# A change to a kernel

A Trainium2 kernel in raw Bass. Each change is traced through the code before it is run; then its result is given, and at the end why.

## The inputs

From the reference program:

~~~python
D_MODEL = 1024
BATCH = 1
SEQ = 512
DEPTH = 2
BLOCK_Q = 128
EPS = 1e-6
NEG_INF = -1e30
ROPE_THETA = 10000.0
MLA_HEADS = 8
MLA_Q_RANK = 256
MLA_KV_RANK = 128
MLA_NOPE = 64
MLA_ROPE = 32
MLA_QK = MLA_NOPE + MLA_ROPE
MLA_V = 64
SB_HEADS = 8
SB_DIM = 64
SB_WIDTH = SB_HEADS * SB_DIM
FOX_HEADS = 16
FOX_DIM = 64
FOX_WIDTH = FOX_HEADS * FOX_DIM
D_FF = ((8 * D_MODEL // 3 + 255) // 256) * 256
EVEN_IN = MLA_Q_RANK + MLA_KV_RANK + MLA_ROPE + 3 * SB_WIDTH
EVEN_OUT = MLA_HEADS * MLA_V + SB_WIDTH
ODD_IN = 3 * FOX_WIDTH + FOX_HEADS
ODD_OUT = FOX_WIDTH
DEPTH_2 = 1
N_MEM = 256
MLSTM_HEADS = 4
MLSTM_HEAD_DIM = D_MODEL // MLSTM_HEADS
MLSTM_DIM = MLSTM_HEADS * MLSTM_HEAD_DIM
MLSTM_CHUNK = 128
CONV_WIDTH = 4
SGU_GROUPS = 8
SGU_GROUP_DIM = D_MODEL // SGU_GROUPS
SGU_DIM = SGU_GROUPS * SGU_GROUP_DIM
SGU_CHUNK = 128
N_BRANCH = 2
IN_WIDTHS = (2 * MLSTM_DIM, MLSTM_DIM, MLSTM_DIM, MLSTM_HEADS, MLSTM_HEADS, SGU_DIM, SGU_DIM, N_BRANCH * D_MODEL)
def setup_inputs(seed=0):
    out = dict(first_inputs(seed))
    for name, value in second_inputs(seed + 1).items():
        if name != "x":
            out[name + "_2"] = value
    return out
def setup_inputs(seed=0):
    import zlib
    import numpy as np
    out = dict(_drawn_inputs(seed))
    spreads = {}
    factors = {'l0_mla_q_a_norm': 3.482,
     'l0_mla_q_norm': 2.677,
     'l0_mla_k_norm': 2.927,
     'norm_mix_g_2': 4.083,
     'b_gate_2': 8.0,
     'conv_b_2': 35.214,
     'mh_norm_g_2': 8.0,
     'sgu_norm_g_2': 5.923,
     'b_s_2': 5.2,
     'norm_x_g_2': 8.0,
     'norm_mem_g_2': 8.0,
     'norm_moe_g_2': 3.078,
     'b_rg_2': 29.988,
     'b_re_2': 19.912,
     'norm_f_g_2': 7.947}
    for name, (base, spread) in spreads.items():
        noise = np.random.default_rng([zlib.crc32(name.encode()), seed]).standard_normal(out[name].shape)
        drawn = base * np.exp(spread * noise) if base else spread * noise
        out[name] = __import__('jax').numpy.asarray(drawn.astype(out[name].dtype))
    for name, factor in factors.items():
        out[name] = (out[name] * factor).astype(out[name].dtype)
    return out
~~~

## The kernel

This version passes the check below. Parts that the changes do not touch are left out, as marked.

~~~python
from contextlib import ExitStack
import numpy as np
import concourse.bass as bass
from concourse import mybir
F32 = mybir.dt.float32
I32 = mybir.dt.int32
F32R = mybir.dt.float32r
U32 = mybir.dt.uint32
ALU = mybir.AluOpType
ACT = mybir.ActivationFunctionType
AX = mybir.AxisListType.X
P = 128
S = 512
NT = S // P
D = 1024
KD = D // P
# ... lines 17 to 20 left out
SLOT = 4096
NS = 3
PIECE = 2048
# ... lines 24 to 28 left out
QK = NOPE + RO
MH = 8
# ... lines 31 to 41 left out
G8 = 8
NE = 32
# ... lines 44 to 50 stand in the diff
        self.h, self.l, self.high_f = high, low, high.bitcast(F32)
    def __getitem__(self, at):
        return Pair(self.h[at], self.l[at])
class Chain:
    def __init__(self, eng, sem):
        self.eng, self.sem, self.n = eng, sem, 0
    def mark(self, ins):
        self.n += 1
        ins.then_inc(self.sem, 1)
# ... lines 60 to 68 left out
def kernel_body(nc, I, out):
# ... lines 70 to 72 left out
    def sb(name, shape, dt=F32):
        return ctx.enter_context(nc.sbuf_tensor(name, shape, dt))
    def sem(name):
        return ctx.enter_context(nc.semaphore(name))
    with ctx:
        def sb_twice(name, shape):
            plain = sb(name, shape)
            at = nc.sbuf_base - 4 * int(np.prod(shape[1:]))
            return plain, nc.alloc_sbuf_tensor_at(name + "_parts", shape, F32R, offset=at)
        ident = sb("ident", [P, P])
# ... lines 83 to 85 left out
        rank1 = sb("rank1", [P, P])
# ... lines 87 to 90 left out
        eidx = sb("eidx", [P, NE])
# ... lines 92 to 114 left out
        actT, actR = sb_twice("actT", [P, KD, S])
# ... lines 116 to 120 left out
        def area(base, off, *shape, dt=F32):
            n = int(np.prod(shape))
            assert base + off + n <= free, (off, n, free - base)
            at = (base + off, n, dt == F32R)
            if at not in placed:
                placed[at] = nc.alloc_sbuf_tensor_at(f"area{len(placed)}", [P, n], dt, offset=arena + 4 * (base + off))
            v = placed[at][:, :]
            if len(shape) == 2:
                v = v.rearrange("p (a b) -> p a b", b=shape[1])
            if len(shape) == 3:
                v = v.rearrange("p (a b c) -> p a b c", b=shape[1], c=shape[2])
            return v
# ... lines 133 to 139 left out
        def moe(off, *shape):
            return area(NS * SLOT + NMB * 2 * MP, off, *shape)
        ps = ctx.enter_context(nc.psum_tensor("ps", [P, NBANK, BANK], F32))
# ... lines 143 to 169 left out
        s_pt, s_pe = sem("s_pt"), sem("s_pe")
# ... lines 171 to 179 stand in the diff
        q_ms, q_mr, q_dg, q_mt, q_mh = (sem(n) for n in ("q_ms", "q_mr", "q_dg", "q_mt", "q_mh"))
        l_ws, l_me = sem("l_ws"), sem("l_me")
        b_sc, b_t1, b_sp, b_m1, b_w, b_m2 = (sem(n) for n in ("b_sc", "b_t1", "b_sp", "b_m1", "b_w", "b_m2"))
# ... lines 183 to 196 stand in the diff
            counts[s.name] = b + n
# ... lines 198 to 206 left out
        class Weights:
            def __init__(self, loads, kt, n, runs, last=True):
# ... lines 209 to 217 left out
                for i, (k0, k1) in enumerate(self.cuts):
                    b = len(pieces) % 2
                    used = (mm, self.m0 + runs) if last and i == len(self.cuts) - 1 else (pu, use(pu, 1) + 1)
# ... lines 221 to 223 left out
            def product(self, pe, operands, dst, free, need=None, mid=None):
                for i, (k0, k1) in enumerate(self.cuts):
                    pe.wait_ge(w_lo, self.at + i + 1)
# ... lines 227 to 244 left out
        def high(eng, p):
# ... lines 246 to 251 left out
            else:
                eng.activation(w.h, raw, ACT.Copy).then_inc(w_hi, 1)
        def low(dve, p):
            raw, _, w, _ = pieces[p]
            dve.wait_ge(w_hi, p + 1)
            dve.tensor_tensor(w.l, raw, w.high_f, ALU.subtract).then_inc(w_lo, 1)
# ... lines 258 to 288 left out
        class Groups:
# ... lines 290 to 302 left out
            def wait_free(self, eng, g):
                if self.held[g]:
                    other, at = self.held[g]
                    if other.freed[at][0]:
                        eng.wait_ge(*other.freed[at])
# ... lines 308 to 313 left out
        class Norm:
# ... lines 315 to 322 left out
            def chunk_act(self, act, k):
# ... lines 324 to 327 left out
                act.activation(low_x.h[:, k, :], xT[:, k, :], ACT.Copy, scale=self.g(k)).then_inc(n_hi, 1)
# ... lines 329 to 368 left out
        def norm_stage(src, dst, gain, tiles, buf, early=None):
# ... lines 370 to 474 left out
        def take_act(act, src, dst, scale=1.0):
# ... lines 476 to 478 left out
        def plain_stage(jobs, gr, norm, norm_job, norm_g, split, meet=True):
            order = [job for job, _, _, _ in jobs]
# ... lines 481 to 518 left out
        def out_stage(src, wts, gain, row=True, before=None, ready=None):
# ... lines 520 to 526 left out
            first = jobs[0].w.at
# ... lines 528 to 578 left out
        def product_stage(oT, need, first, wts, gain, row=True):
# ... lines 580 to 608 left out
        def ffn(norm, before, wg, wu, wd, gain, row=True):
# ... lines 610 to 618 left out
            for c0, c1 in runs:
# ... lines 620 to 628 left out
                for h in range(2):
                    for a, b in ((k0, mid), (mid, k1)):
                        jobs.append((Cols(gr, g, gu[:, a - k0:, :], S,
                                          [(kpc(wd[a * P:b * P, h * 512:h * 512 + 512]), 0)], kt=b - a,
                                          more=b < k1, past=a > k0), "down" if b == k1 else "more", (h, a)))
# ... lines 634 to 720 left out
        class Attention:
# ... lines 722 to 833 left out
            def dve(self, dve, ch, v):
                units, mlstm, length = self.units, self.mlstm, self.length
                last = 4 <= v < units + 4 and len(self.vb) > 1
# ... lines 837 to 1059 left out
        def angles_dve(dve, ch):
# ... lines 1061 to 1065 left out
            magic = 1.5 * 2.0 ** 23
# ... lines 1067 to 1106 left out
        if on(1):
# ... lines 1108 to 1182 left out
            def l0_act(act, ch):
# ... lines 1184 to 1225 left out
                for n in range(2 * NT):
# ... lines 1227 to 1230 left out
                    dst = head_sq[:, n % 2, 0:MH * QK] if n < NT else (
# ... lines 1232 to 1383 left out
            Pb2, PT2, T1 = work(3072, 4, 512), work(5120, 2, 512), work(6144, 4, 512)
# ... lines 1385 to 1420 left out
            def sb_copy(act, u):
                if 0 <= u < U0:
# ... lines 1423 to 1426 left out
                    act.activation(PT2[:, u % 2, 0:L], ps[:, 5, 0:L], ACT.Copy).then_inc(b_pe, 1)
# ... lines 1428 to 1435 left out
            def sb_less(dve, ch, u, scanned):
                if 0 <= u < U0:
                    p = Pb2[:, u % 4, 0:causal(u)]
                    ch.wait(scanned)
                    dve.tensor_tensor(p, sb_bank(u), p, ALU.subtract).then_inc(b_w, 1)
# ... lines 1441 to 1512 left out
        nothing = maskz[:, 0:256].rearrange("p (o c) -> p o c", o=1).to_broadcast([P, 4, 256])
# ... lines 1514 to 1520 stand in the diff
            FW = 65
            PAIR = 4 * NT * FW
            fox_qk = work(A0, KD * PAIR).rearrange("p (a w b t c) -> p a w b t c", a=KD, w=2, b=2, t=NT)
# ... lines 1524 to 1560 left out
            def fp_act(act, ch):
                n = 0
                fsp.start(act)
                for job, R, j in qk_jobs:
# ... lines 1565 to 1567 left out
                    for t in range(NT):
# ... lines 1569 to 1572 left out
                        act.activation(head_rows(R, t, j), job.src(t).rearrange("p (a b c) -> p a b c", b=2, c=64),
                                       ACT.Copy, scale=rx[:, t:t + 1]).then_inc(ea, 1)
# ... lines 1575 to 1636 left out
            def fp_po(po, ch):
# ... lines 1638 to 1640 left out
                for which, R in enumerate((FQr, FKr)):
# ... lines 1642 to 1644 left out
                    po.tensor_tensor(s_, s_, nhalf[:, :].to_broadcast([P, nn]), ALU.pow).then_inc(rsd, 1)
# ... lines 1646 to 1658 left out
            first, to = [], 2 * PIECE * (1 - len(pieces) % 2)
# ... lines 1660 to 1667 left out
        if on(5):
# ... lines 1669 to 1938 left out
            def mg_dve(dve, ch):
# ... lines 1940 to 1944 left out
                def finish(n, j, t):
                    kind, half, bcol = spec[j][1:]
# ... lines 1947 to 2009 left out
            def mg_po(po, ch):
                po.wait_ge(q_rd, 1)
                ch(po.tensor_scalar(st[:, 0:16], st[:, 0:16], 1.0 / DH, EPS, ALU.mult, ALU.add))
                po.tensor_tensor(st[:, 0:16], st[:, 0:16], nhalf[:, :].to_broadcast([P, 16]), ALU.pow).then_inc(q_rt, 1)
# ... lines 2014 to 2017 left out
                po.tensor_tensor(ss[:, 0:4], ss[:, 0:4], nhalf[:, :].to_broadcast([P, 4]), ALU.pow).then_inc(q_vr, 1)
# ... lines 2019 to 2023 left out
                po.tensor_tensor(ss[:, 4:6], ss[:, 4:6], nhalf[:, :].to_broadcast([P, 2]), ALU.pow).then_inc(q_mr, 1)
# ... lines 2025 to 2028 left out
        if on(6):
# ... lines 2030 to 2058 left out
            first, to = [], 2 * PIECE * (1 - len(pieces) % 2)
# ... lines 2060 to 2066 left out
        if on(7):
            NR, NPB = 5, 4
            PB = NR * SLOT
# ... lines 2070 to 2092 stand in the diff
            ROW = early_work(1808, NT, NE)
            T32 = early_work(1936, 2 * NT, NE)
            LT = early_work(2192, S)
# ... lines 2096 to 2098 left out
            extra = early_work(2752, NE)
            before_e = early_work(2784, NE)
            shift = early_work(2816, NE)
            row0 = early_work(2848, NE)
# ... lines 2103 to 2110 stand in the diff
            gt = Groups(8, "X")
            for g in range(8):
                gt.freed[g] = norm.freed if g == 1 else (None, 0)
            m_lt, m_lg, m_as, m_rk, m_e1, m_e2 = (sem(n) for n in ("m_lt", "m_lg", "m_as", "m_rk", "m_e1", "m_e2"))
            m_xt, m_id, m_is, m_fin, m_sel = (sem(n) for n in ("m_xt", "m_id", "m_is", "m_fin", "m_sel"))
# ... lines 2116 to 2121 stand in the diff
            def first_of(dve, ch, oh, vals, m, n, tmpv):
                ch(dve.tensor_reduce(m, vals, AX, ALU.max))
                ch(dve.tensor_tensor(oh, vals, b3(m, n), ALU.is_equal))
                ch(dve.tensor_tensor(oh, oh, desc[:, NE - n:NE].rearrange("p (o c) -> p o c", o=1
                                                                          ).to_broadcast([P, NT, n]), ALU.mult))
                ch(dve.tensor_reduce(tmpv, oh, AX, ALU.max))
# ... lines 2128 to 2152 stand in the diff
                        to = ps[:, 2 + 2 * (t % 3) + c, j * P:j * P + P]
                        pe.matmul(to, low_x.h[:, 4 * c + j, t * P:t * P + P], identR[:, :], start=True, stop=False)
                        m = pe.matmul(to, low_x.l[:, 4 * c + j, t * P:t * P + P], identR[:, :], start=False, stop=True)
                m.then_inc(m_xt, 1)
            def router_pe(pe):
# ... lines 2158 to 2179 left out
                wide = P + NE
                pe.matmul(ps[:, 0, 0:wide], tri[:, :], flat, start=True, stop=False)
                for d in range(1, NT + 1):
                    m = pe.matmul(ps[:, 0, NE * d:wide], ones[:, :], flat[:, 0:wide - NE * d], start=False, stop=(d == NT))
# ... lines 2184 to 2190 stand in the diff
                                      start=(t == 0), stop=(t == NT - 1))
                    m.then_inc(m_fr, 1)
                turn_rows(pe, 0)
            def first_rows_act(act):
                for c in range(2):
                    act.wait_ge(m_fr, c + 1)
                    act.activation(XR[0][:, c * 512:c * 512 + 512], ps[:, 2 + c, :], ACT.Copy).then_inc(m_fe, 1)
            def router_act(act, ch):
                act.activation(identR[:, :], ident[:, :], ACT.Copy).then_inc(m_id, 1)
# ... lines 2200 to 2212 left out
                act.activation(s1[:, 5, :], s1[:, 5, :], ACT.Exp).then_inc(m_e2, 1)
            def router_dve(dve, ch):
                norm.sums_dve(dve, gt, 1)
# ... lines 2216 to 2222 stand in the diff
                    ch.mark(dve.scalar_tensor_tensor(out=LG[:, t, :],
# ... lines 2224 to 2229 left out
                T1 = T32[:, 0:NT, :]
# ... lines 2231 to 2241 left out
                first_of(dve, ch, A2[:, NT:2 * NT, :], T1, m2, NE, w_)
                dve.tensor_tensor(As[:, 0:NT, :], A2[:, 0:NT, :], A2[:, NT:2 * NT, :], ALU.add).then_inc(m_as, 1)
                dve.tensor_tensor(s1[:, 5, :], m2, m1, ALU.subtract).then_inc(m_e1, 1)
# ... lines 2245 to 2265 stand in the diff
                for k in range(2):
# ... lines 2267 to 2274 left out
                ch(dve.tensor_scalar(s1[:, 7, :], s1[:, 5, :], 1.0, None, ALU.add))
                ch(dve.tensor_tensor(s1[:, 6, :], s1[:, 6, :], s1[:, 7, :], ALU.mult))
                ch(dve.reciprocal(gate[:, 0, :], s1[:, 6, :]))
# ... lines 2278 to 2284 stand in the diff
                                     ALU.is_lt))
                ch(dve.tensor_reduce(val[0:1, 1:1 + NOVER], h1, AX, ALU.add))
                ch(dve.tensor_scalar(val[0:1, 1:1 + NOVER], val[0:1, 1:1 + NOVER], NE - 1.0, None, ALU.min))
                dve.tensor_copy(ft[0:1, :], val[0:1, :]).then_inc(m_done, 1)
            def ex_po(po, ch):
# ... lines 2290 to 2293 left out
                po.wait_ge(zeroed, 16 * len(blocks_to_zero))
                for k in range(2):
                    for t in range(NT):
                        po.indirect_dma_start(
                            out=xs, out_offset=bass.IndirectOffsetOnAxis(ap=rowu[:, k * NT + t:k * NT + t + 1], axis=0),
                            in_=xn[:, t, :], in_offset=None).then_inc(m_sc, 16)
# ... lines 2300 to 2306 stand in the diff
                    act.wait_ge(x_use, p - NPB + 1)
                act.activation(w.h, raw, ACT.Copy).then_inc(x_hi, 1)
            def split_low(dve, p):
# ... lines 2310 to 2408 stand in the diff
                    for q in range(NOVER):
                        nest.enter_context(eng.If(n_over > q))
# ... lines 2411 to 2534 stand in the diff
            fsq = area(0, 8 * D, D)
            y = area(0, 9 * D, NT, D)
# ... lines 2537 to 2556 left out
            def fin_dve(dve, ch):
# ... lines 2558 to 2561 left out
                for t in range(NT):
                    for k in range(2):
# ... lines 2564 to 2566 left out
                        if k == 0:
                            dve.wait_ge(tr, trf + t + 1)
                            rows = ps[:, 2 * t:2 * t + 2, :]
                        else:
                            rows = y[:, t, :].rearrange("p (b c) -> p b c", b=2)
# ... lines 2572 to 2598 left out
        def run(eng, which, chain):
            ch = Chain(eng, chain)
            met = 0
            for n, st_ in enumerate(stages):
                if which == 3:
                    for at, dst, src, s in late:
                        if at == n:
                            eng.dma_start(dst, src).then_inc(s, 16)
# ... lines 2607 to 2625 left out
        def _(sp):
            def small_rows():
                for dst, src in crows[NROW:]:
                    sp.dma_start(dst, src).then_inc(c_row, 16)
# ... lines 2630 to 2632 left out
            for c, (loads, kt, n, _) in enumerate(chunks):
                if c >= NS:
                    sp.wait_ge(w_lo, chunks[c - NS][3])
                v = ring[c % NS][:, :kt * n].rearrange("p (k c) -> p k c", c=n)
                for src, c0 in loads:
                    with nc.allow_non_contiguous_dma(reason="narrow weights: gates and router"):
                        sp.dma_start(v[:, :, c0:c0 + src.shape[2]], src).then_inc(w_full[c % NS], 16)
# ... lines 2640 to 2645 left out
                if FIRST_ZERO <= c < FIRST_ZERO + len(blocks_to_zero):
                    if c == FIRST_ZERO:
                        sp.wait_ge(c_id, 1)
# ... lines 2649 to 2651 left out
            assert len(chunks) >= FIRST_ZERO + len(blocks_to_zero)
            if on(7):
                def load(i, e):
# ... lines 2655 to 2666 stand in the diff
                sp.wait_ge(m_done, 1)
                sp.wait_ge(m_gt, 2)
# ... lines 2669 to 2687 stand in the diff
                for t in range(NT):
                    sp.wait_ge(xsd, last_x[1] + t + 1)
                    sp.dma_start(out[0, t * P:(t + 1) * P, :], y[:, t, :]).then_inc(out_s, 16)
            sp.wait_ge(out_s, 16 * NT)
# ... lines 2692 to 2715 left out
~~~

## The check

Each version is built for the chip and then run in the instruction-level simulator with its race detector on. The run must end, and the outputs must be finite and agree with the reference within bounds. A version can fail by a data race, a semaphore race, a deadlock, NaN or inf, wrong values, a read of memory that it has not written, or a refusal by the build. The simulator fills memory that was never written with NaN and refuses most reads of bytes that still belong to an earlier tile. The race detector takes semaphore waits and drains, with what follows from them, as order. Queue order serves between TensorE's matmuls and transposes, except in the row-tile case below; on another engine it does not order a compute instruction's write after an earlier compute instruction's read, whatever the distance. It also counts as data races, when nothing orders them, two engines on one PSUM bank and 32-partition quadrant, reads included; two matmuls from different row tiles of one tiling mode into one bank and quadrant; and two Pool instructions in which different Q7 cores both read or both write the same 16 partitions, the cores being counted from each operand's start partition. A wait on an engine's compute instruction covers its earlier compute instructions. Most reads of SBUF or PSUM bytes last written under another tensor's name are refused, padding included.

## Change 1, to the kernel above

~~~diff
--- before.py
+++ after.py
@@ -44,7 +44,9 @@
 NGR = 4
 EPG = NE // NGR
 EF = 512
-NOVER = 7
+BL = 64
+NOVER = 15
+NROWS = 3072
 START, END = 1, 7
 class Pair:
     def __init__(self, high, low):
@@ -171,9 +173,9 @@
         s_o, s_on = sem("s_o"), sem("s_on")
         s_nm, s_oh, s_ol = sem("s_nm"), sem("s_oh"), sem("s_ol")
         s_pr, s_pre = sem("s_pr"), sem("s_pre")
-        s_t1, s_sp, s_m1, s_w, s_m2 = sem("s_t1"), sem("s_sp"), sem("s_m1"), sem("s_w"), sem("s_m2")
+        s_t1 = sem("s_t1")
         out_s = sem("out_s")
-        f_ab, f_ln, f_sum, f_cum, f_ct = (sem(n) for n in ("f_ab", "f_ln", "f_sum", "f_cum", "f_ct"))
+        f_ab, f_ln, f_sum, f_cum = (sem(n) for n in ("f_ab", "f_ln", "f_sum", "f_cum"))
         i_in, i_ct = sem("i_in"), sem("i_ct")
         q_hs, q_rd, q_rt, q_hn = (sem(n) for n in ("q_hs", "q_rd", "q_rt", "q_hn"))
         q_vs, q_vr, q_vn, q_wt, q_wm, q_mix = (sem(n) for n in ("q_vs", "q_vr", "q_vn", "q_wt", "q_wm", "q_mix"))
@@ -183,14 +185,14 @@
         b_ex, b_pt, b_pe, b_o, b_on = (sem(n) for n in ("b_ex", "b_pt", "b_pe", "b_o", "b_on"))
         h_hi, h_rk, h_sq, h_rd, h_sum, h_inv = (sem(n) for n in ("h_hi", "h_rk", "h_sq", "h_rd", "h_sum", "h_inv"))
         m_gxh, m_gxl, m_gt = sem("m_gxh"), sem("m_gxl"), sem("m_gt")
-        m_si, m_hb, m_tr, m_hh, m_hl = sem("m_si"), sem("m_hb"), sem("m_tr"), sem("m_hh"), sem("m_hl")
+        m_si, m_hb, m_tr, m_hh = sem("m_si"), sem("m_hb"), sem("m_tr"), sem("m_hh")
         m_o, m_st = sem("m_o"), sem("m_st")
         x_hi, x_lo, x_use = sem("x_hi"), sem("x_lo"), sem("x_use")
         g_in = [sem(f"g_in{j}") for j in range(8)]
         g_use = sem("g_use")
         if on(7):
-            obuf = nc.dram_tensor("expert_rows", [(NE + NOVER) * P, D], F32, kind="Internal").ap()
-            xs = nc.dram_tensor("expert_inputs", [(NE + NOVER) * P, D], F32, kind="Internal").ap()
+            obuf = nc.dram_tensor("expert_rows", [NROWS, D], F32, kind="Internal").ap()
+            xs = nc.dram_tensor("expert_inputs", [NROWS, D], F32, kind="Internal").ap()
         counts = {}
         def use(s, n):
             b = counts.get(s.name, 0)
@@ -1514,7 +1516,7 @@
         FIRST_ZERO = 10
         blocks_to_zero = []
         if on(7):
-            blocks_to_zero = [(xs, n) for n in range(NE + NOVER)] + [(obuf, n) for n in range(NE, NE + NOVER)]
+            blocks_to_zero = [(xs, n) for n in range(NROWS // P)] + [(obuf, n) for n in range(NE * BL // P, NROWS // P)]
         if on(2):
             norm, split = ffn(norm, split, I["l0_w_gate"], I["l0_w_up"], I["l0_w_down"], G_A1, False)
         if on(3):
@@ -2070,23 +2072,24 @@
             EX = PB + NPB * 2 * PIECE
             def moe(off, *shape):
                 return area(EX, off, *shape)
-            def moe_parts(high, low, *shape):
-                return Pair(*(area(EX, off, *shape, dt=F32R) for off in (high, low)))
             def early_work(off, *shape):
                 return area(3 * SLOT, off, *shape)
             raws = ring + [area(0, i * SLOT, SLOT) for i in range(NS, NR)]
             XR = [moe(0, D), moe(D, D)]
             HS = moe(2048, 512)
             HB = moe(2560, 512)
-            HT = moe_parts(3072, 3584, 4, P)
+            HT = moe(3072, 4, P)
+            US = moe(3584, 512)
             OB = moe(4096, D)
-            s1 = early_work(3712, 16, NT)
+            s1 = early_work(3920, 16, NT)
             gate = rinv[:, :].rearrange("p (k t) -> p k t", k=2)
             identR = area(PB + 2 * 2 * PIECE, 0, P, dt=F32R)
             gfin = moe(0, D)
-            x_halves = actR[:, :, :].rearrange("p (b a) s -> p b (a s)", b=4)
-            XT = [Pair(*(x_halves[:, 2 * b + i, :].rearrange("p (k s) -> p k s", s=P) for i in range(2)))
-                  for b in range(2)]
+            def pair_of_blocks(v, i):
+                return v[:, 4 * i:4 * i + 4, :].rearrange("p a s -> p (a s)").rearrange(
+                    "p (b k c) -> p b k c", b=2, k=KD)
+            XT = [pair_of_blocks(actR, i) for i in range(2)]
+            XT_high = [pair_of_blocks(actT, i) for i in range(2)]
             LG = early_work(1024, NT, NGR + NE)
             A2 = early_work(1168, 2 * NT, NE)
             As = early_work(1424, NT + 1, NE)
@@ -2103,8 +2106,9 @@
             val = early_work(2880, 16)
             hits = early_work(2912, NOVER, NE)
             xn = area(4 * SLOT, 0, NT, D)
-            chosen = early_work(3136, NT, P)
-            first_rank = early_work(3648, NT)
+            chosen = early_work(3392, NT, P)
+            chosen_by_block = early_work(3392, 2 * NT, BL)
+            first_rank = early_work(3904, NT, 2)
             rowu = sb("rowu", [P, 2 * NT], U32)
             rw = Weights([(kpc(I["w_rg_2"][0]), 0), (kpc(I["w_re_2"][0]), NGR)], KD, P, 1)
             split.w.append(rw)
@@ -2116,6 +2120,7 @@
             m_fr, m_fe = sem("m_fr"), sem("m_fe")
             m_xn, m_row, m_done, m_sc = sem("m_xn"), sem("m_row"), sem("m_done"), sem("m_sc")
             m_xr = [sem("m_xr0"), sem("m_xr1")]
+            m_gl, m_gs, m_ul, m_us, m_dn, m_hz = (sem(n) for n in ("m_gl", "m_gs", "m_ul", "m_us", "m_dn", "m_hz"))
             w_raw = w_moe + [sem(f"w_raw{i}") for i in range(NS, NR)]
             def b3(v, n):
                 return v.rearrange("p (a o) -> p a o", o=1).to_broadcast([P, v.shape[1], n])
@@ -2128,25 +2133,23 @@
                 ch(dve.tensor_tensor(oh, oh, b3(tmpv, n), ALU.is_equal))
             order = [(0, 0), (0, 1)]
             for n in range(NE):
-                order += ([(0, 2), (1, 0), (1, 1)] if n == 0 else
-                          [(n + 1, 0), (n, 2), (n + 1, 1)] if n + 1 < NE else [(n, 2)])
+                order += [(n + 1, 0), (n + 1, 1), (n, 2)] if n + 1 < NE else [(n, 2)]
             for n in range(NE, NE + NOVER):
                 order += [(n, j) for j in range(3)]
             place_of = {m: i for i, m in enumerate(order)}
-            def pieces_of(n, j):
-                i = place_of[n, j]
-                return 2 * i, 2 * i + 1
-            def used(n, j):
-                return pieces_of(n, j)[1] + 1
+            def piece(n, j, half):
+                return 4 * n + 2 * j + half
+            def rows_of(n):
+                return n // 2 if n < NE else NE // 2 + n - NE
+            def side_of(n):
+                return n % 2 if n < NE else 0
             def raw_matrix(i):
                 return raws[i % NR].rearrange("p (k c) -> p k c", c=(EF, EF, D)[order[i][1]])
             def split_of(p):
-                w = raw_matrix(p // 2)
-                kt = w.shape[1] // 2
+                w = raw_matrix(place_of[p // 4, p % 4 // 2])
                 at = 2 * PIECE * (p % NPB)
                 h = p % 2
-                return w[:, kt * h:kt * h + kt, :], Pair(*(area(PB, at + o, kt, w.shape[2], dt=F32R)
-                                                           for o in (0, PIECE)))
+                return w[:, 4 * h:4 * h + 4, :], Pair(*(area(PB, at + o, 4, EF, dt=F32R) for o in (0, PIECE)))
             def rows_pe(pe, t):
                 for c in range(2):
                     for j in range(4):
@@ -2184,7 +2187,7 @@
                 m.then_inc(m_rk, 1)
             def first_rows_pe(pe):
                 pe.wait_ge(m_xn, NT)
-                pe.wait_ge(m_sel, NT)
+                pe.wait_ge(m_sel, 1)
                 for c in range(2):
                     for t in range(NT):
                         m = pe.matmul(ps[:, 2 + c, :], chosen[:, t, :], xn[:, t, c * 512:c * 512 + 512],
@@ -2216,7 +2219,7 @@
                 dve.wait_ge(mm, rw.m0 + 1)
                 dve.tensor_copy(LT[0:NGR + NE, :], ps[0:NGR + NE, 0, :]).then_inc(m_lt, 1)
                 ch.mark(dve.memset(As[:, NT, :], 0.0))
-                ch.mark(dve.tensor_scalar(row0, eidx[:, :], float(P), -1.0, ALU.mult, ALU.add))
+                ch.mark(dve.tensor_scalar(row0, eidx[:, :], float(BL), -1.0, ALU.mult, ALU.add))
                 dve.wait_ge(m_lg, 1)
                 norm.wait_col(dve)
                 for t in range(NT):
@@ -2245,21 +2248,25 @@
                 split_low(dve, 0)
                 dve.wait_ge(m_rk, 1)
                 RK = ps[:, 0, 0:P].rearrange("p (t e) -> p t e", t=NT)
-                ch(dve.tensor_tensor(first_rank, RK[:, :, 0], As[:, 0:NT, 0], ALU.mult))
-                for t in range(NT):
-                    dve.tensor_scalar(chosen[:, t, :], rank1[:, :], first_rank[:, t:t + 1], None,
-                                      ALU.is_equal).then_inc(m_sel, 1)
+                ch(dve.tensor_tensor(first_rank, RK[:, :, 0:2], As[:, 0:NT, 0:2], ALU.mult))
+                wide = [P, 2 * NT, BL]
+                dve.tensor_tensor(chosen_by_block,
+                                  rank1[:, 0:BL].rearrange("p (o s) -> p o s", o=1).to_broadcast(wide),
+                                  first_rank.rearrange("p t b -> p (t b)").rearrange("p (a o) -> p a o", o=1
+                                                                                    ).to_broadcast(wide),
+                                  ALU.is_equal).then_inc(m_sel, 1)
                 cnt = ps[:, 0, P:P + NE]
-                ch(dve.tensor_scalar(extra, cnt, P + 0.5, None, ALU.is_gt))
-                ch(dve.scalar_tensor_tensor(out=extra, in0=cnt, scalar=2 * P + 0.5, in1=extra, op0=ALU.is_gt, op1=ALU.add))
-                ch(dve.scalar_tensor_tensor(out=extra, in0=cnt, scalar=3 * P + 0.5, in1=extra, op0=ALU.is_gt, op1=ALU.add))
+                magic = 1.5 * 2.0 ** 23
+                ch(dve.tensor_scalar(extra, cnt, 1.0 / BL, -1.0 / BL - 0.5 + 0.5 / BL, ALU.mult, ALU.add))
+                ch(dve.tensor_scalar(extra, extra, magic, magic, ALU.add, ALU.max))
+                ch(dve.tensor_scalar(extra, extra, magic, None, ALU.subtract))
                 ch(dve.tensor_tensor_scan(before_e, ones[:, 0:NE], extra, 0.0, ALU.mult, ALU.add))
                 ch.mark(dve.tensor_tensor(ROW, RK, row0.rearrange("p (o e) -> p o e", o=1).to_broadcast([P, NT, NE]),
                                           ALU.add))
                 ch(dve.tensor_tensor(shift, before_e, extra, ALU.subtract))
                 ch(dve.tensor_tensor(shift, shift, eidx[:, :], ALU.subtract))
-                ch(dve.tensor_scalar(shift, shift, float(P), float((NE - 1) * P), ALU.mult, ALU.add))
-                ch(dve.scalar_tensor_tensor(out=T1, in0=RK, scalar=P + 0.5,
+                ch(dve.tensor_scalar(shift, shift, float(BL), float((NE - 1) * BL), ALU.mult, ALU.add))
+                ch(dve.scalar_tensor_tensor(out=T1, in0=RK, scalar=BL + 0.5,
                                             in1=shift.rearrange("p (o e) -> p o e", o=1).to_broadcast([P, NT, NE]),
                                             op0=ALU.is_gt, op1=ALU.mult))
                 ch(dve.tensor_tensor(ROW, ROW, T1, ALU.add))
@@ -2278,7 +2285,6 @@
                 ch.mark(dve.tensor_tensor(gate[:, 1, :], gate[:, 0, :], s1[:, 5, :], ALU.mult))
                 h1 = hits[0:1, :, :]
                 wide = [1, NOVER, NE]
-                ch.mark(dve.memset(val[:, 8:16], 0.0))
                 ch.mark(dve.tensor_copy(val[:, 0:1], before_e[:, NE - 1:NE]))
                 ch(dve.tensor_tensor(h1, before_e[0:1, :].rearrange("p (o c) -> p o c", o=1).to_broadcast(wide),
                                      rank1[0:1, 0:NOVER].rearrange("p (q o) -> p q o", o=1).to_broadcast(wide),
@@ -2300,7 +2306,7 @@
                     po.memset(em[:, k:k + 1], 0.0).then_inc(m_is, 1)
             def split_high(act, p):
                 raw, w = split_of(p)
-                i = p // 2
+                i = place_of[p // 4, p % 4 // 2]
                 if p % 2 == 0:
                     act.wait_ge(w_raw[i % NR], 16 * (i // NR + 1))
                 if p >= NPB:
@@ -2310,99 +2316,104 @@
                 raw, w = split_of(p)
                 dve.wait_ge(x_hi, p + 1)
                 dve.tensor_tensor(w.l, raw, w.high_f, ALU.subtract).then_inc(x_lo, 1)
-            def turn_rows(pe, n):
-                if n:
-                    pe.wait_ge(m_xr[n % 2], 16 * (n // 2 + n % 2))
+            def turn_rows(pe, m):
+                if m:
+                    pe.wait_ge(m_xr[m % 2], 16 * (m // 2 + m % 2))
                 else:
                     pe.wait_ge(m_fe, 2)
                 for half in range(2):
-                    if n:
-                        pe.wait_ge(m_gxl, 2 * (n - 1) + half + 1)
+                    if m:
+                        pe.wait_ge(m_gxl, 2 * (m - 1) + half + 1)
                     for j in range(4):
-                        m = pe.transpose(ps[:, 2 + half, j * P:j * P + P],
-                                         XR[n % 2].rearrange("p (s k) -> p k s", k=KD)[:, 4 * half + j, :], ident[:, :])
-                    m.then_inc(m_gt, 1)
-            def cols_high(act, n):
+                        t = pe.transpose(ps[:, 2 + half, j * P:j * P + P],
+                                         XR[m % 2].rearrange("p (s k) -> p k s", k=KD)[:, 4 * half + j, :], ident[:, :])
+                    t.then_inc(m_gt, 1)
+            def turned_rows(half, sides):
+                return ps[:, 2 + half, :].rearrange("p (k b s) -> p b k s", k=4, b=2)[:, 0:sides]
+            def cols_high(act, m, sides=2):
                 for half in range(2):
-                    act.wait_ge(m_gt, 2 * n + half + 1)
-                    act.activation(XT[n % 2].h[:, 4 * half:4 * half + 4, :],
-                                   ps[:, 2 + half, :].rearrange("p (k s) -> p k s", k=4), ACT.Copy).then_inc(m_gxh, 1)
-            def cols_low(dve, n):
+                    act.wait_ge(m_gt, 2 * m + half + 1)
+                    act.activation(XT[m % 2][:, 0:sides, 4 * half:4 * half + 4, 0:BL], turned_rows(half, sides),
+                                   ACT.Copy).then_inc(m_gxh, 1)
+            def cols_low(dve, m, sides=2):
                 for half in range(2):
-                    dve.wait_ge(m_gxh, 2 * n + half + 1)
-                    d = XT[n % 2][:, 4 * half:4 * half + 4, :]
-                    dve.tensor_tensor(d.l, ps[:, 2 + half, :].rearrange("p (k s) -> p k s", k=4), d.high_f,
-                                      ALU.subtract).then_inc(m_gxl, 1)
-            def three(pe, dst, a, b, first, last):
-                pe.matmul(dst, a.h, b.h, start=first, stop=False)
-                pe.matmul(dst, a.l, b.h, start=False, stop=False)
-                return pe.matmul(dst, a.h, b.l, start=False, stop=last)
+                    dve.wait_ge(m_gxh, 2 * m + half + 1)
+                    k = slice(4 * half, 4 * half + 4)
+                    dve.tensor_tensor(XT[m % 2][:, 0:sides, k, BL:P], turned_rows(half, sides),
+                                      XT_high[m % 2][:, 0:sides, k, 0:BL], ALU.subtract).then_inc(m_gxl, 1)
             def up(pe, n, j, half):
-                p = pieces_of(n, j)[half]
-                if half == 0:
-                    if j == 0:
-                        pe.wait_ge(m_gxl, 2 * n + (2 if n else 1))
-                        if n:
-                            pe.wait_ge(m_si, n)
-                    elif n:
-                        pe.wait_ge(m_hb, n)
-                if n == 0 and j == 0 and half:
-                    pe.wait_ge(m_gxl, 2)
+                if half == 0 and n:
+                    pe.wait_ge(*((m_gs, n) if j == 0 else (m_us, n)))
+                if j == 0:
+                    pe.wait_ge(m_gxl, 2 * rows_of(n) + half + 1)
+                p = piece(n, j, half)
                 pe.wait_ge(x_lo, p + 1)
-                w = split_of(p)[1]
+                x, w = XT[rows_of(n) % 2], split_of(p)[1]
                 for k in range(4):
-                    m = three(pe, ps[:, 4 + j, :], XT[n % 2][:, 4 * half + k, :], w[:, k, :],
-                              half == 0 and k == 0, half == 1 and k == 3)
+                    pe.matmul(ps[:, 4 + j, :], x[:, side_of(n), 4 * half + k, :], w.h[:, k, :],
+                              start=(half == 0 and k == 0), stop=False)
+                    m = pe.matmul(ps[:, 4 + j, :], x[:, side_of(n), 4 * half + k, :], w.l[:, k, :],
+                                  start=False, stop=(half == 1 and k == 3))
                 m.then_inc(x_use, 1)
+            def gate_low(act, n):
+                act.wait_ge(x_use, piece(n, 0, 1) + 1)
+                if n:
+                    act.wait_ge(m_hb, n)
+                act.activation(HS[0:BL, :], ps[BL:P, 4, :], ACT.Copy).then_inc(m_gl, 1)
+            def gate_sum(dve, n):
+                dve.wait_ge(m_gl, n + 1)
+                dve.tensor_tensor(HS[0:BL, :], ps[0:BL, 4, :], HS[0:BL, :], ALU.add).then_inc(m_gs, 1)
+            def silu(act, n):
+                act.wait_ge(m_gs, n + 1)
+                act.activation(HS[0:BL, :], HS[0:BL, :], ACT.Silu).then_inc(m_si, 1)
+            def up_low(act, n):
+                act.wait_ge(x_use, piece(n, 1, 1) + 1)
+                if n:
+                    act.wait_ge(m_hb, n)
+                act.activation(US[0:BL, :], ps[BL:P, 5, :], ACT.Copy).then_inc(m_ul, 1)
+            def gated(dve, n):
+                dve.wait_ge(m_ul, n + 1)
+                dve.tensor_tensor(US[0:BL, :], ps[0:BL, 5, :], US[0:BL, :], ALU.add).then_inc(m_us, 1)
+                dve.wait_ge(m_us, n + 1)
+                dve.wait_ge(m_si, n + 1)
+                if n:
+                    dve.wait_ge(m_tr, n)
+                dve.tensor_tensor(HB[0:BL, :], HS[0:BL, :], US[0:BL, :], ALU.mult).then_inc(m_hb, 1)
             def turn(pe, n):
                 pe.wait_ge(m_hb, n + 1)
                 if n:
-                    pe.wait_ge(m_hl, n)
+                    pe.wait_ge(m_hh, n)
+                else:
+                    pe.wait_ge(m_hz, 1)
                 for j in range(4):
                     m = pe.transpose(ps[:, 1, j * P:j * P + P], HB.rearrange("p (s k) -> p k s", k=4)[:, j, :],
                                      ident[:, :])
                 m.then_inc(m_tr, 1)
-            def down(pe, n, half):
-                p = pieces_of(n, 2)[half]
-                if half == 0:
-                    pe.wait_ge(m_hl, n + 1)
-                    if n:
-                        pe.wait_ge(m_o, 2 * n)
-                pe.wait_ge(x_lo, p + 1)
-                w = split_of(p)[1]
-                for k in range(2):
-                    for c in range(2):
-                        m = three(pe, ps[:, 6 + c, :], HT[:, 2 * half + k, :], w[:, k, c * 512:c * 512 + 512],
-                                  half == 0 and k == 0, half == 1 and k == 1)
-                m.then_inc(x_use, 1)
-            def silu(act, n):
-                act.wait_ge(x_use, used(n, 0))
-                if n:
-                    act.wait_ge(m_hb, n)
-                act.activation(HS, ps[:, 4, :], ACT.Silu).then_inc(m_si, 1)
-            def gated(dve, n):
-                dve.wait_ge(x_use, used(n, 1))
-                dve.wait_ge(m_si, n + 1)
-                if n:
-                    dve.wait_ge(m_tr, n)
-                dve.tensor_tensor(HB, HS, ps[:, 5, :], ALU.mult).then_inc(m_hb, 1)
-            def turned_high(act, n):
+            def turned_copy(act, n):
                 act.wait_ge(m_tr, n + 1)
                 if n:
-                    act.wait_ge(x_use, used(n - 1, 2))
-                act.activation(HT.h, ps[:, 1, :].rearrange("p (k s) -> p k s", k=4), ACT.Copy).then_inc(m_hh, 1)
-            def turned_low(dve, n):
-                dve.wait_ge(m_hh, n + 1)
-                dve.tensor_tensor(HT.l, ps[:, 1, :].rearrange("p (k s) -> p k s", k=4), HT.high_f,
-                                  ALU.subtract).then_inc(m_hl, 1)
+                    act.wait_ge(m_dn, n)
+                act.activation(HT, ps[:, 1, :].rearrange("p (k s) -> p k s", k=4), ACT.Copy).then_inc(m_hh, 1)
+            def down(pe, n):
+                pe.wait_ge(m_hh, n + 1)
+                if n:
+                    pe.wait_ge(m_o, 2 * n)
+                i = place_of[n, 2]
+                pe.wait_ge(w_raw[i % NR], 16 * (i // NR + 1))
+                w = raw_matrix(i)
+                for k in range(4):
+                    for c in range(2):
+                        m = pe.matmul(ps[:, 6 + c, :], HT[:, k, :], w[:, k, c * 512:c * 512 + 512],
+                                      start=(k == 0), stop=(k == 3))
+                m.then_inc(m_dn, 1)
             def store(act, n):
-                act.wait_ge(x_use, used(n, 2))
+                act.wait_ge(m_dn, n + 1)
                 if n:
                     act.wait_ge(m_st, n * 16)
                 for h in range(2):
-                    act.activation(OB[:, h * 512:h * 512 + 512], ps[:, 6 + h, :], ACT.Copy).then_inc(m_o, 1)
+                    act.activation(OB[0:BL, h * 512:h * 512 + 512], ps[0:BL, 6 + h, :], ACT.Copy).then_inc(m_o, 1)
                 act.wait_ge(m_o, n * 2 + 2)
-                act.dma_start(obuf[n * P:n * P + P, :], OB).then_inc(m_st, 16)
+                act.dma_start(obuf[n * BL:n * BL + BL, :], OB[0:BL, :]).then_inc(m_st, 16)
             def over(eng, body):
                 n_over = eng.value_load(ft[0:1, 0:1], min_val=0, max_val=NOVER)
                 with ExitStack() as nest:
@@ -2411,124 +2422,131 @@
                         body(q, NE + q)
             def expert_of(eng, q):
                 return eng.value_load(ft[0:1, 1 + q:2 + q], min_val=0, max_val=NE - 1)
-            main = 2 * 3 * NE
+            main = 4 * NE
             def ex_pe(pe, ch):
                 router_pe(pe)
                 first_rows_pe(pe)
                 for j in range(2):
                     for half in range(2):
                         up(pe, 0, j, half)
-                turn(pe, 0)
-                down(pe, 0, 0)
-                turn_rows(pe, 1)
-                down(pe, 0, 1)
                 for half in range(2):
                     up(pe, 1, 0, half)
-                turn_rows(pe, 2)
+                turn(pe, 0)
                 for half in range(2):
                     up(pe, 1, 1, half)
+                down(pe, 0)
+                turn_rows(pe, 1)
                 for n in range(1, NE):
                     if n + 1 < NE:
-                        up(pe, n + 1, 0, 0)
+                        for half in range(2):
+                            up(pe, n + 1, 0, half)
                     turn(pe, n)
                     if n + 1 < NE:
-                        up(pe, n + 1, 0, 1)
-                    down(pe, n, 0)
-                    if n + 2 < NE:
-                        turn_rows(pe, n + 2)
-                    down(pe, n, 1)
+                        up(pe, n + 1, 1, 0)
+                    down(pe, n)
+                    if n % 2 == 0 and n + 2 < NE:
+                        turn_rows(pe, n // 2 + 1)
                     if n + 1 < NE:
-                        for half in range(2):
-                            up(pe, n + 1, 1, half)
+                        up(pe, n + 1, 1, 1)
                 pe.wait_ge(m_done, 1)
                 def body(q, n):
-                    turn_rows(pe, n)
+                    turn_rows(pe, rows_of(n))
                     for j in range(2):
                         for half in range(2):
                             up(pe, n, j, half)
                     turn(pe, n)
-                    for half in range(2):
-                        down(pe, n, half)
+                    down(pe, n)
                 over(pe, body)
             def ex_act(act, ch):
                 router_act(act, ch)
                 first_rows_act(act)
                 cols_high(act, 0)
+                gate_low(act, 0)
                 split_high(act, 4)
                 silu(act, 0)
                 split_high(act, 5)
+                up_low(act, 0)
                 split_high(act, 6)
-                turned_high(act, 0)
                 split_high(act, 7)
+                split_high(act, 8)
+                gate_low(act, 1)
+                turned_copy(act, 0)
+                split_high(act, 9)
+                silu(act, 1)
+                split_high(act, 10)
+                store(act, 0)
                 cols_high(act, 1)
-                split_high(act, 8)
-                split_high(act, 9)
-                cols_high(act, 2)
-                split_high(act, 10)
                 for n in range(1, NE):
-                    p = 6 * n + 5
-                    store(act, n - 1)
-                    silu(act, n)
-                    for q in range(p, p + 6):
+                    p = 4 * n + 7
+                    more = n + 1 < NE
+                    up_low(act, n)
+                    for q in range(p, p + 2):
                         if q < main:
                             split_high(act, q)
-                        if q == p + 2:
-                            turned_high(act, n)
-                        if q == p + 4 and n + 2 < NE:
-                            cols_high(act, n + 2)
-                store(act, NE - 1)
+                    if more:
+                        gate_low(act, n + 1)
+                    turned_copy(act, n)
+                    if p + 2 < main:
+                        split_high(act, p + 2)
+                    if more:
+                        silu(act, n + 1)
+                    if p + 3 < main:
+                        split_high(act, p + 3)
+                    store(act, n)
+                    if n % 2 == 0 and n + 2 < NE:
+                        cols_high(act, n // 2 + 1)
                 act.wait_ge(m_st, 16 * NE)
                 act.wait_ge(m_done, 1)
                 def body(q, n):
-                    cols_high(act, n)
-                    p = pieces_of(n, 0)[0]
+                    cols_high(act, rows_of(n), 1)
                     for i in range(4):
-                        split_high(act, p + i)
+                        split_high(act, 4 * n + i)
+                    gate_low(act, n)
                     silu(act, n)
-                    for i in range(4, 6):
-                        split_high(act, p + i)
-                    turned_high(act, n)
+                    up_low(act, n)
+                    turned_copy(act, n)
                     store(act, n)
                     act.wait_ge(m_st, 16 * (n + 1))
                 over(act, body)
                 act.activation(mx[:, 0:1], mx[:, 0:1], ACT.Copy).then_inc(m_fin, 1)
             def ex_dve(dve, ch):
                 router_dve(dve, ch)
+                dve.memset(HB[BL:P, :], 0.0).then_inc(m_hz, 1)
                 cols_low(dve, 0)
                 dve.wait_ge(m_is, 1)
                 split_low(dve, 2)
                 split_low(dve, 3)
                 dve.wait_ge(m_is, 2)
+                gate_sum(dve, 0)
                 split_low(dve, 4)
                 gated(dve, 0)
-                turned_low(dve, 0)
-                split_low(dve, 5)
-                split_low(dve, 6)
-                split_low(dve, 7)
+                for p in range(5, 9):
+                    split_low(dve, p)
+                gate_sum(dve, 1)
+                split_low(dve, 9)
+                split_low(dve, 10)
                 cols_low(dve, 1)
-                split_low(dve, 8)
-                split_low(dve, 9)
-                cols_low(dve, 2)
-                split_low(dve, 10)
                 for n in range(1, NE):
-                    p = 6 * n + 5
-                    for q in range(p, p + 6):
+                    p = 4 * n + 7
+                    gated(dve, n)
+                    for q in range(p, p + 2):
                         if q < main:
                             split_low(dve, q)
-                        if q == p:
-                            gated(dve, n)
-                        if q == p + 1:
-                            turned_low(dve, n)
-                        if q == p + 4 and n + 2 < NE:
-                            cols_low(dve, n + 2)
+                    if n + 1 < NE:
+                        gate_sum(dve, n + 1)
+                    if p + 2 < main:
+                        split_low(dve, p + 2)
+                    if n % 2 == 0 and n + 2 < NE:
+                        cols_low(dve, n // 2 + 1)
+                    if p + 3 < main:
+                        split_low(dve, p + 3)
                 dve.wait_ge(m_done, 1)
                 def body(q, n):
-                    cols_low(dve, n)
-                    p = pieces_of(n, 0)[0]
-                    for i in range(6):
-                        split_low(dve, p + i)
+                    cols_low(dve, rows_of(n), 1)
+                    for i in range(4):
+                        split_low(dve, 4 * n + i)
+                    gate_sum(dve, n)
                     gated(dve, n)
-                    turned_low(dve, n)
                 over(dve, body)
             stage(ex_pe, ex_act, ex_dve, ex_po, False)
             gbuf = area(0, 0, 8, D)
@@ -2655,12 +2673,13 @@
                     j = order[i][1]
                     src = I[("w1_2", "w3_2", "w2_2")[j]][0, bass.ds(e, 1)].rearrange("o (p k) c -> p (o k) c", p=P)
                     if i >= NR:
-                        sp.wait_ge(x_lo, 2 * (i - NR) + 2)
+                        n, kind = order[i - NR]
+                        sp.wait_ge(*((m_dn, n + 1) if kind == 2 else (x_lo, piece(n, kind, 1) + 1)))
                     sp.dma_start(raw_matrix(i), src).then_inc(w_raw[i % NR], 16)
-                def load_rows(n):
-                    if n >= 2:
-                        sp.wait_ge(m_gt, 2 * (n - 1))
-                    sp.dma_start(XR[n % 2], xs[n * P:n * P + P, :]).then_inc(m_xr[n % 2], 16)
+                def load_rows(m, first_row, rows):
+                    if m >= 2:
+                        sp.wait_ge(m_gt, 2 * (m - 1))
+                    sp.dma_start(XR[m % 2][0:rows, :], xs[first_row:first_row + rows, :]).then_inc(m_xr[m % 2], 16)
                 sp.wait_ge(w_lo, chunks[-1][3])
                 for i in range(NS):
                     load(i, order[i][0])
@@ -2669,19 +2688,20 @@
                 load(3, order[3][0])
                 load(5, order[5][0])
                 sp.wait_ge(m_sc, 16 * 2 * NT)
-                load_rows(1)
+                load_rows(1, P, P)
                 load(4, order[4][0])
-                load_rows(2)
                 for i in range(6, 3 * NE):
-                    if (i - NR) % 3 == 0 and (i - NR) // 3 + 2 < NE:
-                        load_rows((i - NR) // 3 + 2)
-                    load(i, order[i][0])
+                    n, kind = order[i]
+                    m = n // 2 + 1
+                    if kind == 0 and n % 2 == 0 and m < NE // 2:
+                        load_rows(m, m * P, P)
+                    load(i, n)
                 sp.wait_ge(m_done, 1)
                 n_over = sp.value_load(ft[0:1, 0:1], min_val=0, max_val=NOVER)
                 with ExitStack() as nest:
                     for q in range(NOVER):
                         nest.enter_context(sp.If(n_over > q))
-                        load_rows(NE + q)
+                        load_rows(NE // 2 + q, (NE + q) * BL, BL)
                         e = expert_of(sp, q)
                         for j in range(3):
                             load(3 * (NE + q) + j, e)
~~~

### Trace

1. The diff, hunk by hunk.
- Constants: expert blocks shrink to `BL = 64` rows, `NOVER` becomes 15, and `NROWS` is 3072.
- Semaphores: unused names and `m_hl` go. DRAM tensors `xs` and `obuf` become `[NROWS, D]`.
- Zeroing list: 24 blocks of `xs`, and blocks 16 to 23 of `obuf`.
- SBUF areas: `HT` becomes plain F32, `US` is new, `s1` moves to 3920, and `XT`/`XT_high` are views of `actR`/`actT`.
- `hits`, `chosen`, `chosen_by_block` and `first_rank` get new sizes or places.
- New semaphores `m_gl, m_gs, m_ul, m_us, m_dn, m_hz`, new `order`, `piece`, `rows_of`, `side_of`; `split_of` covers kinds 0 and 1 only.
- Router: one compare for `chosen`, rounding for `extra`, 64-row shifts, and the `val` memset removed.
- Expert bodies: `up` packs high and low rows in one stationary operand (banks 4, 5), `down` is plain fp32 (banks 6, 7), and `turn` uses bank 1.
- The PE, ACT, DVE and SP schedules are rewritten. In SP, `load_rows` takes a row range.

2. Row counts. There are 32*64 = 2048 main rows and 15*64 = 960 overflow rows, 3008 in all, under 3072. 1024 assignments need at most 15 additional blocks: an expert with c tokens needs ceil(c/64)-1, so 16 additional blocks would take over 1024 tokens. `NOVER` holds. The zeroing count is 24+8 = 32, against 39+7 = 46 before, so the `assert` on chunk count only loosens. This closes.

3. Early work. `hits` runs from 2912 to 2912+15*32 = 3392. `chosen` runs from 3392 to 3904, `first_rank` from 3904 to 3912, and `s1` from 3920 to 3984, all below 4096. `chosen` and `chosen_by_block` both have 512 elements at one offset, so `placed` gives one tensor. `val` has 16 columns: 0 is copied and 1..15 come from the reduce, so dropping the memset of 8:16 leaves none unwritten.

4. Does `extra` round properly? For c=64: 1-1/64-0.5+1/128 = 0.492, which rounds to 0. For c=65 it gives 0.508, rounding to 1. For c=0 the value is about -0.508, rounding to -1, and `ALU.max` with `magic` lifts it to 0. The values are right.

5. Are the banks and partitions legal? `gate_low` reads `ps[BL:P, 4, :]` after `x_use >= piece(n,0,1)+1` and writes `HS[0:BL]`. `gate_sum` waits for `m_gl`, has one PSUM input, and the next `up` into bank 4 waits for `m_gs`. For bank 5, `up(n,1,0)` waits `m_us >= n`, which is after ACT's read through `m_ul`. The bottom half of `HB` is zeroed, and `turn(0)` waits `m_hz`. These are ordered.

6. Does `down` get its weights? It waits `w_raw[i % NR] >= 16*(i//NR+1)`. Reuse of a kind-2 slot waits `m_dn >= n+1`; kinds 0 and 1 wait `x_lo`. For (0,2), i=4 and the wait is 16 on slot 4. Slot 4's refill is i=9 and waits `m_dn >= 1`. Closed.

7. `XT_high` reads through `actT` the bytes that `cols_high` writes through `actR`, named `actT_parts`. Does the name rule bite? The old code read them with `high.bitcast(F32)`, which keeps the name. The semaphore order is sound (`m_gxh`). The two handles are a declared pair over one allocation, and the lines that use that pair elsewhere are left out. Read strictly, the rule would refuse the access in `cols_low(dve, 0)`. This stays a possible fault.

8. The load order by hand: indices 0..4 are (0,0), (0,1), (1,0), (1,1), (0,2); 5..7 are (2,0), (2,1), (1,2); 8..10 are (3,0), (3,1), (2,2); 11 is (4,0). SP loads 0..2, then 3, 5, then `load_rows(1, P, P)`, then 4, then `for i in range(6, 3 * NE)`.

9. Which row groups does the loop load? The condition is `kind == 0 and n % 2 == 0` with `m = n // 2 + 1`. At i=6 the kind is 1, at 7 it is 2, and at 8 n=3 is odd. At i=11 n=4, so m=3. The entry with n=2, which would give m=2, is index 5, issued before the loop by a bare `load(5, order[5][0])`. The old `load_rows(2)` is removed, and nothing takes its place. Group 2 (experts 4 and 5) is never loaded.

10. Who waits for group 2? In `ex_pe` at n=2, `turn_rows(pe, 2)` does `pe.wait_ge(m_xr[0], 16*(1+0))`, that is 16. Only even m raises `m_xr[0]`, and group 0 comes from PE through `m_fe` without a DMA. So `m_xr[0]` stands at 0.

11. Can a later load meet that wait? The next even group is m=4, issued when (6,0) comes up, at index 5+3*4 = 17. It begins with `sp.wait_ge(m_gt, 2 * (m - 1))`, 6. `m_gt` is 2 after group 0 and 4 after group 1, and reaches 6 only after `turn_rows(pe, 2)`. At m=3 the wait is 4, so that load passes but raises `m_xr[1]`. PE waits for SP's `m_xr[0]`, and SP waits for PE's `m_gt`. SP may stop even earlier, on a weight slot whose release depends on PE. The cycle holds on every schedule.

12. The earlier pipeline reaches that point. PE passes up(0), up(1,0), turn(0), up(1,1), down(0) and turn_rows(1). With NPB=4, split p waits `x_use >= p-3`: piece 8 needs 5, which up(1,0,0) gives. ACT's `gate_low(1)` needs `x_use` 6, also given before `turn(0)`. For n=1, up(2,0) needs pieces 8 and 9, turn(1) needs `m_hb` 2, and up(2,1,0) needs piece 10; none needs group 2. For n=2, `up(3,0)` and `up(3,1,0)` use `rows_of(3)=1`. Then the stop in step 10 is met.

13. Weighing. The certain fault is the missing load of row group 2, with PE and SP waiting on each other for ever. It comes before any output is written. The name question of step 7 would be met sooner, but it rests on how the paired handles are treated. The forecast is a hang.

Verdict before the run: it deadlocks (chance of passing: 2 in 100).

### Result

The version read memory that it had not written, or went out of bounds.

~~~text
RuntimeError: Attempt to read data for sbuf tensor actT (id: 35) accessed memory that's potentially conflicting with
  - actT_parts_49 (line 83, 
~~~

## Trying a fix

Step 7: `actT` (id 35) is `XT_high`'s name; `actT_parts_49`, from line 83, `sb_twice`'s return, is `actR`'s; the rest is cut. A repair must read under `actR`'s name, bitcast as before. Steps 9 to 11 found the lost group 2 load; it is restored too.

~~~diff
--- before.py
+++ after.py
@@ -2090,5 +2090,5 @@
                     "p (b k c) -> p b k c", b=2, k=KD)
             XT = [pair_of_blocks(actR, i) for i in range(2)]
-            XT_high = [pair_of_blocks(actT, i) for i in range(2)]
+            XT_high = [v.bitcast(F32) for v in XT]
             LG = early_work(1024, NT, NGR + NE)
             A2 = early_work(1168, 2 * NT, NE)
@@ -2691,4 +2691,5 @@
                 load_rows(1, P, P)
                 load(4, order[4][0])
+                load_rows(2, 2 * P, P)
                 for i in range(6, 3 * NE):
                     n, kind = order[i]
~~~

`cols_low` now reads the same bytes under the name that wrote them, with no new storage. Group 2 is loaded after `m_sc`, with `m_gt` already at 2, so `m_xr[0]` reaches 16 before `turn_rows(pe, 2)`; group 4 then brings 32, and group 16 brings 128 as its wait asks. The remaining risk is the four-dimensional bitcast and a fault in the rewritten overflow path or in lines left out. Chance of passing: 80 in 100.

The patched version passed the check.

The pass confirms the pair of edits, though no run tested either alone, and the patched version was not run on a chip. The bitcast line only quiets the check, since `cols_low` reads the same bytes at the same time as before. The restored `load_rows(2, 2 * P, P)` cures a real hang that the failing run never reached. The restored call brings one wait, for `m_gt` at 2, which SP has already passed at its own `sp.wait_ge(m_gt, 2)`. The patch gives up no part of the change.

## Why change 1 failed

The check's text decides: most reads of SBUF or PSUM bytes last written under another tensor's name are refused, and it exempts no paired handles. Before the change `Pair` took `high.bitcast(F32)` of the written view, which kept the writer's name. On a chip the refused read would return the bytes just written, because the offsets agree and the `m_gxh` wait orders write before read. The second fault's rule: a wait needs an increment that does not itself depend on that wait.

The trace in hindsight. Step 7 quoted the right place but left it as "a possible fault", on the thought that left-out lines using the declared pair might excuse it. Step 13 saw that this access comes sooner, in `cols_low(dve, 0)`, and still forecast the later hang.

Steps 9 to 11 hold on the code. The patched version restores the load; the hang itself was not run.

Step 5 left out part of the order: `gate_low` also waits `m_hb >= n` before rewriting `HS`. Step 2's bound is right: 16 additional blocks need at least 16*64 + 1 = 1025 assignments, so 15 stands.

To carry over. When a change reads bytes through another tensor allocated over them, compare the name of the last writer with the name in the read, and rank that refusal by when the read first runs.
